# A change to a kernel

A Trainium2 kernel in raw Bass. Each change is traced through the code before it is run; then its result is given, and at the end why.

## The inputs

From the reference program:

~~~python
D_MODEL = 1024
BATCH = 1
SEQ = 256
DEPTH = 2
N_META = 16
D_RNN = D_MODEL
LRU_HEADS = 16
LRU_HEAD_DIM = D_RNN // LRU_HEADS
CONV_A = 4
LRU_C = 8.0
D_CONV = D_MODEL
CONV_B = 3
N_GROUPS = 4
EXPERTS_PER_GROUP = 8
N_EXPERTS = N_GROUPS * EXPERTS_PER_GROUP
TOP_K = 2
D_EXPERT = D_MODEL // 2
BLK = 128
N_MIXERS = 2
N_A_LAYERS = (DEPTH + 1) // 2
N_B_LAYERS = DEPTH // 2
ALPHA = (2.0 * DEPTH) ** 0.25
BETA = (8.0 * DEPTH) ** -0.25
LN_EPS = 1e-5
SSM_GROUP = 16
N_GROUPS_2 = D_MODEL // SSM_GROUP
SSM_STATE = 64
DT_MIN = 1e-3
DT_MAX = 1e-1
N_HEADS = 8
QK_NOPE = 128
QK_ROPE = 64
V_HEAD = 128
Q_LORA = 384
KV_LORA = 256
ROPE_THETA = 10000.0
Q_BLOCK = 128
SM_SCALE = (QK_NOPE + QK_ROPE) ** -0.5
NEG_INF = -1e30
D_FF = 4 * D_MODEL
N_A_LAYERS_2 = DEPTH // 2
N_B_LAYERS_2 = DEPTH - N_A_LAYERS_2
DN_ALPHA = (2 * DEPTH) ** 0.25
DN_BETA = (8 * DEPTH) ** -0.25
RMS_EPS = 1e-6
_drawn_inputs = setup_inputs
def setup_inputs(seed=0):
    out = dict(first_inputs(seed))
    for name, value in second_inputs(seed + 1).items():
        if name != "x":
            out[name + "_2"] = value
    return out
def setup_inputs(seed=0):
    import zlib
    import numpy as np
    out = dict(_drawn_inputs(seed))
    spreads = {}
    factors = {'lru_conv_b': 3.752,
     'lru_b_a': 8.0,
     'lru_b_i': 8.0,
     'moe_b_group': 8.0,
     'moe_b_expert': 7.02,
     'ssm_lam_re_2': 64.0,
     'ssm_lam_im_2': 45.768,
     'ssm_log_dt_2': 46.848,
     'ssm_b_re_2': 63.936,
     'ssm_b_im_2': 64.0,
     'ssm_c_re_2': 64.0,
     'ssm_c_im_2': 64.0,
     'kv_norm_g_2': 8.0,
     'q_norm_g_2': 8.0}
    for name, (base, spread) in spreads.items():
        noise = np.random.default_rng([zlib.crc32(name.encode()), seed]).standard_normal(out[name].shape)
        drawn = base * np.exp(spread * noise) if base else spread * noise
        out[name] = __import__('jax').numpy.asarray(drawn.astype(out[name].dtype))
    for name, factor in factors.items():
        out[name] = (out[name] * factor).astype(out[name].dtype)
    return out
~~~

## The kernel

This version passes the check below. Parts that the changes do not touch are left out, as marked.

~~~python
from contextlib import ExitStack
import math
import numpy as np
import concourse.bass as bass
from concourse import mybir
F32 = mybir.dt.float32
I32 = mybir.dt.int32
U32 = mybir.dt.uint32
ALU = mybir.AluOpType
ACT = mybir.ActivationFunctionType
AX = mybir.AxisListType
P = 128
D = 1024
DC = D // P
NMETA = 16
SEQ = 256
T = NMETA + SEQ
BLOCKS = [(0, NMETA), (NMETA, P), (NMETA + P, P)]
ALPHA = 4.0 ** 0.25
LN_EPS = 1e-5
RMS_EPS = 1e-6
NG, EPG = 4, 8
NE = NG * EPG
DE = D // 2
CAP = 32
ROUND_ROWS = NE * CAP
MAX_ROUNDS = -(-T // CAP)
SLOT = 4096
NSLOT = 6
# ... lines 30 to 43 left out
SG, SC, SS = 64, 16, 64
# ... lines 45 to 51 left out
BIG = 1.0e30
# ... lines 53 to 58 left out
def first_and_second_block(nc, a, out):
    tab_dram = nc.dram_tensor("s5_tables", [3, P, SLOT], F32).ap()
    ctx = ExitStack()
    with ctx:
# ... lines 63 to 69 left out
        def share(kind, counts):
            total = 0
            for name, n in counts:
                shared[name], base[name] = kind, total
                total += n
        for kind in ("var", "sd", "normed"):
            share(kind, [(f"{n}_{kind}", len(b)) for n, b in ln_blocks.items()])
        for kind in ("turned", "hT"):
            share(kind, [(f"x_{kind}", 6)] + [(f"{n}_{kind}", 2 * len(b)) for n, b in ln_blocks.items()])
        share("mixed", [(f"{n}_mixed", len(b)) for n, b in ln_blocks.items() if n.startswith("mix")])
        share("piece", [(f"{n}_piece", 7 if n.startswith("mlp") else 1) for n in ln_blocks if not n.startswith("ffn")])
# ... lines 81 to 93 stand in the diff
        share("ff_weights", [("sc_weights", SC_UNITS - 1), ("glu_weights", GLU_UNITS)] + [(f"ff_weights{l}", 8) for l in range(2)])
        share("ff_tokens", [("sc_tokens", 1), ("glu_tokens", 1)] + [(f"ff_tokens{l}", 1) for l in range(2)])
        share("dve_constants", [("par_ready", 1), ("lam", 1), ("soft", 1), ("p_half", 1), ("p_theta", 1), ("s5_coef", 1),
                                ("s5_x", 4), ("s5_same", 1), ("s5_shift", 1), ("s5_d", 1), ("maps_ready", 1),
                                ("rot_turns", 1), ("sel_ready", 1), ("s5_u_dve", 2), ("angles", 1)])
        share("act_constants", [("lam_exp", 1), ("p_dt", 1), ("p_tanh", 1), ("p_sin", 4), ("rot_abs", 1), ("rot_ready", 3), ("s5_u_act", 2), ("glu_sig", 4), ("a_tab", 3),
# ... lines 100 to 111 left out
        def S(name):
            name = shared.get(name, name)
            if name not in sems:
                sems[name] = nc.alloc_semaphore(name)
            return sems[name]
        def nth(name, count):
            return S(name), base.get(name, 0) + count
# ... lines 119 to 122 left out
        tmp_a = sb("tmp_a", [P, D])
        rowb = sb("rowb", [P, D])
        multi = sb("multi", [P, 3072])
        ident = sb("ident", [P, P])
        ones = sb("ones", [P, P])
        before = sb("before", [P, P])
# ... lines 129 to 131 left out
        iota_e = sb("iota_e", [P, P])
# ... lines 133 to 135 left out
        first_rows = sb("first_rows", [P, 1])
# ... lines 137 to 141 left out
        choices = sb("choices", [P, 3, 4])
        slots_left = sb("slots_left", [P, 3, 2])
# ... lines 144 to 148 left out
        ps = ctx.enter_context(nc.psum_tensor("ps", [P, 8, 512], F32))
# ... lines 150 to 163 left out
        one_hot = rowb[:, 0:3 * P].rearrange("p (b s) -> p b s", b=3)
        meta_w = [rowb[:, 384 + 64 * b:448 + 64 * b].rearrange("p (q t) -> p q t", q=4) for b in range(2)]
        silu = [rowb[:, 512 + 128 * b:640 + 128 * b] for b in range(2)]
        hid = [rowb[:, 768 + 128 * b:896 + 128 * b] for b in range(2)]
        quad_sum, meta_quads = rowb[:, 0:NMETA], multi[:, 2048:3072]
        y_out = [multi[:, 2048 + 256 * b:2304 + 256 * b] for b in range(2)]
        hidT = [multi[:, 2560 + 128 * b:2688 + 128 * b] for b in range(2)]
# ... lines 171 to 178 left out
        lw, lo = a["lru_w_in"][0], a["lru_w_out"][0]
# ... lines 180 to 215 left out
        place, turn, at = {}, {}, 0
        turns = [0] * NSLOT
        holder = [None] * NSLOT
        free_when = {}
        expert_slots, expert_turn, expert_free, expert_order = {}, {}, {}, {}
        def place_experts(l):
# ... lines 222 to 228 left out
            for e in range(NE):
                for kind in ("gate", "up", "down"):
                    if e == EXTRA or (e, kind) == (EARLY, "down"):
                        expert_slots[l, e, kind] = None
                        continue
                    turned = e if e < EXTRA else e - 1
                    s = sets[turned % 2][kind]
# ... lines 236 to 242 stand in the diff
                at += NSLOT // 2
            else:
                s = at % NSLOT
                place[name], turn[name] = s, turns[s]
                free_when[name], holder[s] = holder[s], over
                turns[s] += 1
                at += 1
# ... lines 250 to 266 left out
        def pair_part(j, first, n=1):
            bank, at = next((pair_bank[j % 4][i], row.index(first)) for i, row in enumerate(((2, 6, 1, 3), (4, 5, 7))) if first in row)
# ... lines 269 to 272 left out
        def first_sums(p_):
            at = (2048, 5120)[p_] if p_ < 2 else 8192 + 4096 * (p_ % 2)
# ... lines 275 to 328 left out
        HC = TC // 2
# ... lines 330 to 351 left out
        def sc_part(u, first, n=1):
# ... lines 353 to 362 left out
        xT = [region(DC * CAP * b, DC, CAP) for b in range(2)]
# ... lines 364 to 464 left out
        def by_row(x):
            return x.rearrange("p (i r) -> p r i", r=4)
        def picked_by_row(c, n):
            return ps[:, 6, 0:2 * P].rearrange("p (i c) -> p c i", c=DC)[:, c:c + n, :]
# ... lines 469 to 564 left out
        def _(pool):
            step = [0]
            def link(ins):
                step[0] += 1
                ins.then_inc(S("pool_step"), 1)
                pool.wait_ge(*nth("pool_step", step[0]))
# ... lines 571 to 583 left out
            for l in range(2):
# ... lines 585 to 588 left out
                pool.dma_start(b_route[0:1, l, 0:NG], a["moe_b_group"][l:l + 1, :]).then_inc(S("route_loaded"), 16)
# ... lines 590 to 651 left out
            for g in range(DC + 1):
                if g < DC:
# ... lines 654 to 658 left out
                    nc.gpsimd.tensor_tensor(v[:, 1], p1[:, 1], p2[:, 0], ALU.subtract).then_inc(S("s5_v"), 1)
# ... lines 660 to 675 left out
        def _(pe):
# ... lines 677 to 690 left out
            def project(name, c, bank, t0, n, sem_):
# ... lines 692 to 736 left out
            def rows_by_products(n, ready, first=4, order=((1, 0), (2, 0), (1, 1), (2, 1), (6, 0), (5, 0), (6, 1), (5, 1))):
                for i, j in order + ((3, 0), (3, 1), (7, 0), (7, 1), (4, 0), (4, 1)):
                    if i == 1:
                        slot_wait(pe, f"{pieces_of[n]}{j}")
                        pe.wait_ge(*nth(ready, (first, 8)[j]))
# ... lines 742 to 749 left out
                        mm.then_inc(S(f"{n}_piece"), 1)
            def gate_up(x, bank, gu, chunks=range(DC)):
                for k in chunks:
                    for q in range(4):
# ... lines 754 to 759 stand in the diff
                for k in range(4):
                    w = halves[k // 2].rearrange("p (k n) -> p k n", k=2)
                    for q in range(4):
                        mm = pe.matmul(ps[32 * q:32 * q + 32, bank, 0:256], hT_[:, 32 * k:32 * k + 32],
# ... lines 764 to 767 left out
            def dispatch(blocks, bank):
                for k in range(DC):
                    at = CAP * k
# ... lines 771 to 775 left out
            def pick_rows(l, blocks, e):
                for i, b in enumerate(blocks):
                    m = BLOCKS[b][1]
                    for q in range(4):
                        mm = pe.matmul(ps[32 * q:32 * q + 32, 6, 0:2 * P], one_hot[0:m, i, CAP * (e % GROUP):CAP * (e % GROUP) + CAP],
                                       hres[0:m, b, 2 * P * q:2 * P * q + 2 * P], start=(i == 0), stop=(i == len(blocks) - 1),
                                       skip_group_check=True)
                mm.then_inc(S(f"rows_picked{l}"), 1)
# ... lines 784 to 838 left out
            def keep_busy(n):
                for _ in range(n):
                    pe.matmul(ps[:, 5, 0:288], before[:, :], w_route[:, 1, :, :].rearrange("p k n -> p (k n)"), start=True, stop=True)
            def moe(l):
                blocks = moe_blocks[l]
                nb = len(blocks)
                def logits(i):
                    b = blocks[i]
                    t0, m = BLOCKS[b]
                    out_ = ps[0:m, 7, 36 * i:36 * i + 36]
                    for k in range(DC):
                        pe.matmul(out_, hT[:, k, t0:t0 + m], w_route[:, l, k, :], start=(k == 0 and b == 1), stop=False,
                                  skip_group_check=True)
                    return pe.matmul(out_, ones[0:1, 0:m], b_route[0:1, l, :], start=False, stop=(i == nb - 1),
                                     skip_group_check=True)
# ... lines 854 to 856 left out
                for i in range(nb):
                    transposes(f"mix{l}", blocks, f"mix{l}_normed", only=i)
                    if blocks[i] >= 1:
                        if blocks[i] == 1:
                            keep_busy(2 if l == 0 else 4)
                            pe.wait_ge(*nth(f"mix{l}_var", nb))
                        pe.wait_ge(*nth(f"mix{l}_hT", 2 * i + 2))
                        mm = logits(i)
                    if blocks[i] == 1:
                        if l == 0:
# ... lines 867 to 886 stand in the diff
                    for i, b in enumerate(blocks):
                        m = BLOCKS[b][1]
                        at = BLOCKS[b][0] - (0 if l == 0 else NMETA)
                        mm = pe.transpose(ps[0:4, 7, at:at + m], choices[0:m, i, :], ident[0:m, 0:m])
                    mm.then_inc(S(f"choices_turned{l}"), 1)
# ... lines 892 to 906 left out
                for e in range(NE):
                    b = e % 2
                    pe.wait_ge(*nth(f"xT_ready{l}", 1 if e == 0 else e + 2))
# ... lines 910 to 913 left out
                    if gate_ is None:
                        pe.wait_ge(*nth(f"extra_gu{l}", 32))
                        gu = extra_gu[l].rearrange("p (u k n) -> p k u n", u=2, k=DC)
                    else:
                        for kind in ("gate", "up"):
                            pe.wait_ge(loaded[expert_slots[l, e, kind]], (expert_turn[l, e, kind] + 1) * 16)
                        gu = pair(gate_)
                    if e >= 2:
                        pe.wait_ge(*nth(f"y_ready{l}", e - 1))
                    if e == 0:
# ... lines 924 to 932 stand in the diff
                        spread_choices()
                        rounds = pe.value_load(rounds_i[0:1, l:l + 1], min_val=1, max_val=MAX_ROUNDS)
                    if e >= 2:
                        weigh_in(e - 1)
                    if e in KEEP_AT:
                        keep_rows(KEEP_AT.index(e) + 1)
                    if 1 <= e and e + 1 < NE:
                        pe.wait_ge(*nth(f"one_hots{l}", (e + 1) // GROUP + 2))
# ... lines 941 to 944 left out
                        pe.wait_ge(*nth(f"xT_ready{l}", e + 2))
                        pick_rows(l, blocks, e + 1)
                    pe.wait_ge(*nth(f"hidT_ready{l}", e + 1))
# ... lines 948 to 950 left out
                    elif e == EXTRA:
                        pe.wait_ge(*nth("extra_down", 16 * (l + 1)))
                        last = halves_of(extra_down[l])
                    else:
# ... lines 955 to 960 stand in the diff
                    if l == 0 and e == META_AT:
                        pe.wait_ge(*nth("xT_ready0", META_AT + 3))
                        for c in range(DC):
                            mm = pe.transpose(ps[:, 6, NMETA * c:NMETA * c + NMETA], hres[0:NMETA, 0, P * c:P * c + P], ident[0:NMETA, 0:NMETA])
# ... lines 965 to 972 left out
                with pe.If(rounds > 1):
                    pe.wait_ge(*nth(f"y_ready{l}", NE))
                    with pe.Fori(1, rounds) as r:
                        with pe.Fori(0, NE) as e:
                            n = (r - 1) * NE + e
                            pe.wait_ge(*nth(f"more_slots{l}", n + 1))
                            dispatch(blocks, 6).then_inc(S(f"more_dispatched{l}"), 1)
                            pe.wait_ge(*nth(f"more_xT{l}", n + 1))
                            pe.wait_ge(*nth(f"more_loaded{l}", (n + 1) * 48))
                            gate_up(xT[0], 4, pair(0)).then_inc(S(f"more_gate_up{l}"), 1)
                            pe.wait_ge(*nth(f"more_hidT{l}", n + 1))
                            down(hidT[0], 4, halves_of(ring[:, 2, :])).then_inc(S(f"more_used{l}"), 1)
# ... lines 985 to 1052 left out
            pe.matmul(ps[:, 4, 0:NTAIL], ones[:, :], meta_acc[:, 0, :], start=True, stop=True).then_inc(S("meta_summed"), 1)
# ... lines 1054 to 1069 left out
            pe.matmul(ps[:, 5, 0:NTAIL], ones[:, :], meta_acc[:, 1, :], start=True, stop=True).then_inc(S("meta_squared"), 1)
# ... lines 1071 to 1375 left out
        def _(act):
            A = nc.scalar.activation
            step = [0]
            def link(ins):
                step[0] += 1
                ins.then_inc(S("act_step"), 1)
                act.wait_ge(*nth("act_step", step[0]))
            def evac_turned(n, blocks, bank=0, only=None):
                for i, b in enumerate(blocks):
# ... lines 1385 to 1387 left out
                    for h in range(2):
                        j = 2 * i + h
                        act.wait_ge(*nth(f"{n}_turned", j + 1))
                        if n == "ffn1":
                            A(hT[:, 4 * h:4 * h + 4, NMETA:T].rearrange("p m (k c) -> p m k c", k=CHUNK)[:, :, :, 32 * i:32 * i + 32],
                              ps[:, bank + j % 2, :].rearrange("p (m c k) -> p m k c", m=4, k=CHUNK), ACT.Copy).then_inc(S(f"{n}_hT"), 1)
# ... lines 1394 to 1449 left out
            def moe(l):
                blocks = moe_blocks[l]
# ... lines 1452 to 1462 left out
                evac_turned(f"mix{l}", blocks, only=nb - 1)
                act.wait_ge(*nth(f"glog{l}", 1))
                rt = tmp_a[:, :]
                A(rt[:, 16:16 + 4 * nb], rt[:, 0:4 * nb], ACT.Exp).then_inc(S(f"gexp{l}"), 1)
                act.wait_ge(*nth(f"vdiff{l}", 1))
# ... lines 1468 to 1474 stand in the diff
                        A(flat[:, 0:nt], ps[0:4, 7, 0:nt], ACT.Copy).then_inc(S(f"choices_flat{l}"), 1)
                    if e == 1:
                        act.wait_ge(*nth(f"choices_spread{l}", 1))
                        A(spread[:, :, 0:nt], ps[:, 0:4, 0:nt], ACT.Copy).then_inc(S(f"spread_out{l}"), 1)
# ... lines 1479 to 1486 left out
                with act.If(rounds > 1):
                    with act.Fori(1, rounds) as r:
                        with act.Fori(0, NE) as e:
# ... lines 1490 to 1494 left out
                            A(silu[0], ps[:, 4, 0:P], ACT.Silu).then_inc(S(f"more_silu{l}"), 1)
# ... lines 1496 to 1579 left out
            for b in range(2):
                for i, (bank, n, full, dst) in enumerate(((2, KVL, KVL + ROPE, ckv), (4, QL, QL, cq))):
                    act.wait_ge(*nth("latent", 2 * b + i + 1))
                    A(dst[:, b, :], ps[:, bank + b, 0:full], ACT.Copy).then_inc(S("latent_out"), 1)
# ... lines 1584 to 1634 left out
        def _(dve):
            V = nc.vector
            step = [0]
            def link(ins):
                step[0] += 1
                ins.then_inc(S("dve_step"), 1)
                dve.wait_ge(*nth("dve_step", step[0]))
# ... lines 1642 to 1705 left out
            def mix_norm(n):
                blocks = ln_blocks[n]
# ... lines 1708 to 1715 left out
            def one_hots(l, slots):
                nb = len(moe_blocks[l])
                for i in range(nb):
                    ins = V.tensor_scalar(one_hot[:, i, slots], iota_e[:, slots], slots_left[:, i, 0:1], None, ALU.is_equal)
                link(ins)
                for i in range(nb):
                    ins = V.scalar_tensor_tensor(out=one_hot[:, i, slots], in0=iota_e[:, slots], scalar=slots_left[:, i, 1:2],
                                                 in1=one_hot[:, i, slots], op0=ALU.is_equal, op1=ALU.add)
                ins.then_inc(S(f"one_hots{l}"), 1)
            def next_one_hots(l, g):
                nb = len(moe_blocks[l])
                dve.wait_ge(*nth(f"rows_picked{l}", GROUP * g))
                link(V.tensor_scalar(slots_left[:, 0:nb, :], slots_left[:, 0:nb, :], float(-P), None, ALU.add))
                one_hots(l, slice(0, P))
            def slot_weights(l, e):
                nt = T if l == 0 else SEQ
                w, u, at = weights_t[e % 2][:, 0:nt], weights_u[:, 0:nt], slot_ids[:, e:e + 1]
# ... lines 1733 to 1736 left out
                V.scalar_tensor_tensor(out=w, in0=spread[:, 0, 0:nt], scalar=at, in1=spread[:, 2, 0:nt], op0=ALU.is_equal, op1=ALU.mult)
                link(V.scalar_tensor_tensor(out=u, in0=spread[:, 1, 0:nt], scalar=at, in1=spread[:, 3, 0:nt],
                                            op0=ALU.is_equal, op1=ALU.mult))
                ins = V.tensor_tensor(w, w, u, ALU.add)
                if l == 0:
                    link(ins)
# ... lines 1743 to 1748 stand in the diff
                def v3(t, at, w):
                    return t[:, at:at + nb * w].rearrange("p (b w) -> p b w", b=nb)
                def both_of(t, at, w):
                    return t[:, at:at + 2 * nb * w].rearrange("p (k b w) -> p k b w", k=2, b=nb)
# ... lines 1753 to 1763 stand in the diff
                lo = ps[:, 7, 0:36 * nb].rearrange("p (b n) -> p b n", b=nb)
                def wide(x, w, n=nb):
                    return x.unsqueeze(2).to_broadcast([P, n, w])
                def down_from(w):
                    return from_end[:, NE - w:NE].unsqueeze(1).to_broadcast([P, nb, w])
                for r in range(4):
# ... lines 1770 to 1781 stand in the diff
                    V.scalar_tensor_tensor(out=em[:, j].rearrange("p (g e) -> p g e", g=NG),
                                           in0=pen[:, j].unsqueeze(2).to_broadcast([P, NG, EPG]), scalar=-BIG,
# ... lines 1784 to 1804 stand in the diff
                link(V.tensor_tensor(cmp8, wide(rk, MAX_ROUNDS - 1, 2 * nb),
                                     marks[:, :].unsqueeze(1).to_broadcast([P, 2 * nb, MAX_ROUNDS - 1]), ALU.is_ge))
                link(V.tensor_reduce(p2, cmp8, AX.X, ALU.add))
# ... lines 1808 to 1837 stand in the diff
                return pre[0:SG, i, :]
            def prep_coef():
                dve.wait_ge(*nth("p_dt", 1))
                link(V.tensor_scalar(pr(3), lr, dt, None, ALU.mult))
# ... lines 1842 to 1909 left out
            def prep_input(k):
                if k == 0:
                    dve.wait_ge(*nth("prep_out", 5))
                def wide(t):
                    return t.unsqueeze(2).to_broadcast([P, SG, SC])
# ... lines 1915 to 1926 left out
                def wide(t):
                    return t.unsqueeze(2).to_broadcast([P, ST, SC])
# ... lines 1929 to 1939 left out
            def s5_constants(e):
# ... lines 1941 to 1944 left out
                for n in TURNS_AT.get(e, ()):
# ... lines 1946 to 1955 left out
                    elif n in (10, 11):
                        dve.wait_ge(*nth("prep_turned", n + 1))
                        for h in range(2):
                            r = slice(64 * h, 64 * h + 64)
                            ins = V.tensor_copy(tab_t[r, 16 * (n - 10):16 * (n - 10) + 16, 3 * SC:4 * SC],
                                                ps[r, 6, :].rearrange("p (t e c) -> p t e c", t=16, e=2)[:, :, h, :])
                        ins.then_inc(S("prep_out"), 1)
# ... lines 1963 to 1971 left out
                if e == 16:
# ... lines 1973 to 1975 left out
                    V.tensor_copy(spread_ch.rearrange("p (e k c) -> p e k c", e=2, k=4),
                                  same_ch.rearrange("p (e c) -> p e c", e=2).unsqueeze(2).to_broadcast([P, 2, 4, SC])).then_inc(S("s5_same"), 1)
                if e == 17:
                    link(V.memset(shifted, 0.0))
                    for k in range(1, 4):
                        ins = V.tensor_copy(shifted[:, k - 1, :].rearrange("p (e n) -> p e n", e=2)[:, :, 0:64 - SC * k],
                                            ident[:, :].rearrange("p (e n) -> p e n", e=2)[:, :, SC * k:64])
                    ins.then_inc(S("s5_shift"), 1)
# ... lines 1984 to 1988 left out
            def rotations(e):
                iota_w = iota_c.unsqueeze(1).to_broadcast([P, ST, NCH])
                def wide(i):
                    return phase[:, i, :].unsqueeze(2).to_broadcast([P, ST, NCH])
# ... lines 1993 to 2009 left out
                if e == 13:
# ... lines 2011 to 2016 left out
                    for k in range(CHUNK):
                        ins = V.tensor_copy(eight[:, k, :, k, :], fold_ch.rearrange("p (e c) -> p e c", e=2))
                    ins.then_inc(S("sel_ready"), 1)
            def moe(l):
                blocks = moe_blocks[l]
                mix_norm(f"mix{l}")
                route(l)
                for e in range(NE):
                    b = e % 2
                    if e >= 2:
# ... lines 2027 to 2038 stand in the diff
                            slot_weights(l, first)
                    dve.wait_ge(*nth(f"down{l}", e + 1))
                    V.tensor_copy(y_out[b], ps[:, 4 + b, 0:256]).then_inc(S(f"y_ready{l}"), 1)
# ... lines 2042 to 2048 left out
                with dve.If(rounds > 1):
                    nb, nt = len(blocks), T if l == 0 else SEQ
                    w, u, at = weights_t[0][:, 0:nt], weights_u[:, 0:nt], slot_ids[:, NE:NE + 1]
                    dve.wait_ge(*nth(f"combined{l}", NE))
                    V.tensor_scalar(slots_left[:, 0:nb, :], slots_left[:, 0:nb, :], float(-P), None, ALU.add)
                    V.tensor_scalar(at, slot_ids[:, 0:1], float(ROUND_ROWS), None, ALU.add).then_inc(S(f"more_at{l}"), 1)
                    with dve.Fori(1, rounds) as r:
                        with dve.Fori(0, NE) as e:
                            n = (r - 1) * NE + e
                            dve.wait_ge(*nth(f"more_at{l}", n + 1))
                            for i in range(nb):
                                ins = V.tensor_scalar(one_hot[:, i, 0:CAP], iota_e[:, 0:CAP], slots_left[:, i, 0:1], None, ALU.is_equal)
                            ins.then_inc(S(f"more_firsts{l}"), 1)
                            dve.wait_ge(*nth(f"more_firsts{l}", n + 1))
                            for i in range(nb):
                                ins = V.scalar_tensor_tensor(out=one_hot[:, i, 0:CAP], in0=iota_e[:, 0:CAP], scalar=slots_left[:, i, 1:2],
                                                             in1=one_hot[:, i, 0:CAP], op0=ALU.is_equal, op1=ALU.add)
                            ins.then_inc(S(f"more_slots{l}"), 1)
                            V.scalar_tensor_tensor(out=w, in0=spread[:, 0, 0:nt], scalar=at, in1=spread[:, 2, 0:nt],
                                                   op0=ALU.is_equal, op1=ALU.mult)
                            V.scalar_tensor_tensor(out=u, in0=spread[:, 1, 0:nt], scalar=at, in1=spread[:, 3, 0:nt],
                                                   op0=ALU.is_equal, op1=ALU.mult).then_inc(S(f"more_halves{l}"), 1)
# ... lines 2071 to 2077 left out
                            V.tensor_tensor(hid[0], silu[0], ps[:, 4, P:2 * P], ALU.mult).then_inc(S(f"more_hid{l}"), 1)
                            dve.wait_ge(*nth(f"more_hid{l}", n + 1))
                            V.transpose(hidT[0].rearrange("p (r s) -> p r s", r=4), by_row(hid[0])).then_inc(S(f"more_hidT{l}"), 1)
# ... lines 2081 to 2083 left out
                            V.tensor_scalar(at, at, float(CAP), None, ALU.add).then_inc(S(f"more_at{l}"), 1)
# ... lines 2085 to 2087 left out
                if l == 0:
                    V_x = meta_x.rearrange("p (q h) t -> p h q t", h=2)
                    tail = slice(NMETA - NTAIL, NMETA)
                    for h in range(2):
                        ins = V.scalar_tensor_tensor(out=V_x[:, h], in0=meta_h[:, :, :].rearrange("p (q h) t -> p h q t", h=2)[:, h, :, tail],
# ... lines 2093 to 2095 left out
                    V.tensor_reduce(meta_acc[:, 0, :], meta_x.rearrange("p c t -> p t c"), AX.X, ALU.add).then_inc(S("meta_sum"), 1)
                for i, b in enumerate((1, 2)):
# ... lines 2098 to 2107 left out
                    if l == 0 and i == 0:
# ... lines 2109 to 2113 left out
                        V.tensor_reduce(meta_acc[:, 1, :], meta_x.rearrange("p c t -> p t c"), AX.X, ALU.add).then_inc(S("meta_square"), 1)
# ... lines 2115 to 2134 left out
            ins.then_inc(S("ident"), 1)
# ... lines 2136 to 2183 left out
            for m in range(DC):
# ... lines 2185 to 2191 left out
                ins.then_inc(S("lru_conv"), 1)
# ... lines 2193 to 2197 left out
            V.tensor_scalar(quad_sum, iota_e[:, 0:NMETA], slot_ids[:, NE:NE + 1], None, ALU.is_equal).then_inc(S("quad_sum"), 1)
# ... lines 2199 to 2220 left out
            def sc_joined(u):
# ... lines 2222 to 2228 left out
                V.tensor_tensor(both[:, :, HC:TC], one(sc_u[:, 1]), two_(sc_part(u, 4, 2)), ALU.add).then_inc(S("sc_joined"), 1)
# ... lines 2230 to 2516 left out
~~~

## The check

Each version is built for the chip and then run in the instruction-level simulator with its race detector on. The run must end, and the outputs must be finite and agree with the reference within bounds. A version can fail by a data race, a semaphore race, a deadlock, NaN or inf, wrong values, a read of memory that it has not written, or a refusal by the build. The simulator fills memory that was never written with NaN and refuses most reads of bytes that still belong to an earlier tile. The race detector takes semaphore waits and drains, with what follows from them, as order. Queue order serves between TensorE's matmuls and transposes, except in the row-tile case below; on another engine it does not order a compute instruction's write after an earlier compute instruction's read, whatever the distance. It also counts as data races, when nothing orders them, two engines on one PSUM bank and 32-partition quadrant, reads included; two matmuls from different row tiles of one tiling mode into one bank and quadrant; and two Pool instructions in which different Q7 cores both read or both write the same 16 partitions, the cores being counted from each operand's start partition. A wait on an engine's compute instruction covers its earlier compute instructions. Most reads of SBUF or PSUM bytes last written under another tensor's name are refused, padding included.

## Change 1, to the kernel above

~~~diff
--- before.py
+++ after.py
@@ -81,13 +81,13 @@
         share("products", [(f"{n}_products", 7) for n in ("s5", "mlp0", "mla", "mlp1")])
         share("sums", [(f"{n}_sums", k) for n, k in (("s5", 2), ("mlp0", 8), ("mla", 2), ("mlp1", 8))])
         for kind in ("gate_up", "silu", "hidT_ready", "down", "y_ready", "weights_in_slots", "combined"):
-            share(kind, [(f"{kind}{l}", NE) for l in range(2)])
+            share(kind, [(f"{kind}{l}", NE + (kind == "gate_up")) for l in range(2)])
         share("one_hots", [(f"one_hots{l}", NGRP + 1) for l in range(2)])
         share("rows_picked", [(f"rows_picked{l}", NE) for l in range(2)])
         share("xT_ready", [(f"xT_ready{l}", NE + 1) for l in range(2)])
         for kind in ("logits", "choice", "ranks", "totals", "glog", "gexp", "vdiff", "vexp", "choices_ready",
                      "choices_turned", "choices_flat", "choices_spread", "spread_out", "rounds_known"):
-            share(kind, [(f"{kind}{l}", 1) for l in range(2)])
+            share(kind, [(f"{kind}{l}", 2 if kind in ("choice", "ranks") else 1) for l in range(2)])
         share("masked", [(f"masked{l}", 3 - l) for l in range(2)])
         for kind in ("ff_pair", "ff_copied", "ff_sq"):
             share(kind, [(f"{kind}{l}", NPAIR) for l in range(2)])
@@ -236,7 +236,7 @@
                     expert_slots[l, e, kind] = s
                     expert_turn[l, e, kind], turns[s] = turns[s], turns[s] + 1
                     expert_free[l, e, kind] = holder[s]
-                    holder[s] = (("down" if kind == "down" else "gate_up") + str(l), e + 1)
+                    holder[s] = (f"down{l}", e + 1) if kind == "down" else (f"gate_up{l}", 1 if (e, kind) == (0, "gate") else e + 2)
         for name, _, over in plan:
             if name.startswith("experts"):
                 place_experts(int(name[-1]))
@@ -754,6 +754,13 @@
                         mm = pe.matmul(ps[32 * q:32 * q + 32, bank, 0:256].rearrange("p (u n) -> p u n", u=2),
                                        x[:, k, :], gu[:, k, :, P * q:P * q + P], start=(k == 0), stop=(k == DC - 1))
                 return mm
+            def gate_or_up(x, bank, gu, u, chunks):
+                for k in chunks:
+                    for q in range(4):
+                        mm = pe.matmul(ps[32 * q:32 * q + 32, bank, P * u:P * u + P], x[:, k % 2, k // 2, :],
+                                       gu[:, k, u, 2 * P * (q // 2):2 * P * (q // 2) + 2 * P].rearrange("p (n r) -> p r n", r=2)[:, q % 2, :],
+                                       start=(k == 0), stop=(k == DC - 1))
+                return mm
             def pair(g):
                 return ring[:, g:g + 2, :].rearrange("p u (k n) -> p k u n", k=DC)
             def down(hT_, bank, halves):
@@ -867,20 +874,24 @@
                             logits(0)
                         keep_busy(0 if l == 0 else 1)
                 mm.then_inc(S(f"logits{l}"), 1)
-                keep_busy(8 if l == 0 else 7)
+                def running_ranks(out_, o, w):
+                    for d_ in range(nb):
+                        mm = pe.matmul(out_[:, w * d_:w * nb], (before if d_ == 0 else ones)[:, :], o[:, 0:w * (nb - d_)],
+                                       start=(d_ == 0), stop=(d_ == nb - 1), skip_group_check=True)
+                    mm.then_inc(S(f"ranks{l}"), 1)
+                keep_busy(1)
                 pe.wait_ge(*nth(f"choice{l}", 1))
-                o = rowb[:, 800:800 + 32 * nb]
-                for d_ in range(nb):
-                    mm = pe.matmul(ps[:, 6, 32 * d_:32 * nb], (before if d_ == 0 else ones)[:, :], o[:, 0:32 * (nb - d_)],
-                                   start=(d_ == 0), stop=(d_ == nb - 1), skip_group_check=True)
-                mm.then_inc(S(f"ranks{l}"), 1)
-                for j in range(nb):
-                    mm = pe.matmul(ps[:, 7, P:P + 32], ones[:, :], o[:, 32 * j:32 * j + 32], start=(j == 0), stop=(j == nb - 1),
-                                   skip_group_check=True)
-                mm.then_inc(S(f"totals{l}"), 1)
-                keep_busy(4)
+                running_ranks(ps[:, 4, 384:384 + nb], tmp_a[:, 64:64 + nb], 1)
                 pe.wait_ge(*nth(f"one_hots{l}", 1))
                 pick_rows(l, blocks, 0)
+                def all_ranks():
+                    pe.wait_ge(*nth(f"choice{l}", 2))
+                    o = rowb[:, 800:800 + 32 * nb]
+                    running_ranks(ps[:, 6, 0:32 * nb], o, 32)
+                    for j in range(nb):
+                        mm = pe.matmul(ps[:, 7, P:P + 32], ones[:, :], o[:, 32 * j:32 * j + 32], start=(j == 0), stop=(j == nb - 1),
+                                       skip_group_check=True)
+                    mm.then_inc(S(f"totals{l}"), 1)
                 def turn_choices():
                     pe.wait_ge(*nth(f"choices_ready{l}", 1))
                     pe.wait_ge(*nth(f"rounds_known{l}", 1))
@@ -924,9 +935,7 @@
                         gate_up(xT[0], 4, gu, range(0, DC // 2))
                         pe.wait_ge(*nth(f"xT_ready{l}", 2))
                         gate_up(xT[0], 4, gu, range(DC // 2, DC)).then_inc(S(f"gate_up{l}"), 1)
-                        pe.wait_ge(*nth(f"one_hots{l}", 2))
-                        pick_rows(l, blocks, 1)
-                        turn_choices()
+                        all_ranks()
                     else:
                         gate_up(xT[b], 4 + b, gu).then_inc(S(f"gate_up{l}"), 1)
                     if e == 1:
@@ -955,6 +964,10 @@
                         pe.wait_ge(loaded[down_], (expert_turn[l, e, "down"] + 1) * 16)
                         last = halves_of(ring[:, down_, :])
                     down(hidT[b], 4 + b, last).then_inc(S(f"down{l}"), 1)
+                    if e == 0:
+                        pe.wait_ge(*nth(f"one_hots{l}", 2))
+                        pick_rows(l, blocks, 1)
+                        turn_choices()
                     if e == 1:
                         pe.wait_ge(*nth(f"spread_out{l}", 1))
                         weigh_in(0)
@@ -1468,7 +1481,7 @@
                 A(rt[:, 36:36 + nb], rt[:, 32:32 + nb], ACT.Exp).then_inc(S(f"vexp{l}"), 1)
                 for e in range(NE):
                     b = e % 2
-                    act.wait_ge(*nth(f"gate_up{l}", e + 1))
+                    act.wait_ge(*nth(f"gate_up{l}", e + 2))
                     A(silu[b], ps[:, 4 + b, 0:P], ACT.Silu).then_inc(S(f"silu{l}"), 1)
                     if e == 0:
                         act.wait_ge(*nth(f"choices_turned{l}", 1))
@@ -1743,6 +1756,14 @@
                     ins = V.tensor_tensor(meta_w[e % 2], w[:, 0:NMETA].unsqueeze(1).to_broadcast([P, 4, NMETA]),
                                           quarter[:, 0:4].unsqueeze(2).to_broadcast([P, 4, NMETA]), ALU.mult)
                 ins.then_inc(S(f"weights_in_slots{l}"), 1)
+            def inner_rows(l, e):
+                b = e % 2
+                dve.wait_ge(*nth(f"silu{l}", e + 1))
+                link(V.tensor_tensor(hid[b], silu[b], ps[:, 4 + b, P:2 * P], ALU.mult))
+                V.transpose(hidT[b].rearrange("p (r s) -> p r s", r=4), by_row(hid[b])).then_inc(S(f"hidT_ready{l}"), 1)
+            def turn_rows(l, e):
+                dve.wait_ge(*nth(f"rows_picked{l}", e + 1))
+                V.transpose(xT[e % 2], picked_by_row(0, DC)).then_inc(S(f"xT_ready{l}"), 1)
             def route(l):
                 nb = len(moe_blocks[l])
                 rt, rb = tmp_a[:, :], rowb[:, :]
@@ -1753,11 +1774,12 @@
                 glog, gm = v3(rt, 0, NG), rt[:, 12:12 + nb]
                 gexp, vdiff, vexp = v3(rt, 16, NG), rt[:, 32:32 + nb], rt[:, 36:36 + nb]
                 gsum, gidx, pen = rt[:, 40:40 + nb], rt[:, 44:44 + nb], v3(rt, 48, NG)
-                v1, v2, p1 = (rt[:, 64 + 4 * j:64 + 4 * j + nb] for j in range(3))
+                p1, largest = rt[:, 72:72 + nb], v3(rt, 176, 8)
+                first, far, leads = (rt[:, at:at + nb] for at in (64, 68, 84))
                 cmax, nround, fl = rt[:, 96:97], rt[:, 97:98], rt[:, 100:108]
                 ix, rk, p2 = (rt[:, at:at + 2 * nb] for at in (112, 120, 128))
                 from_end = rt[:, 136:168]
-                em, ind = v3(rb, 0, NE), v3(rb, 96, NE)
+                em, at_least, own = v3(rb, 0, NE), both_of(rb, 384, NE), v3(rt, 256, NE)
                 o12 = both_of(rb, 192, NE)
                 both = v3(rb, 800, NE)
                 picked, cmp8 = both_of(rb, 384, NE), rb[:, 576:576 + 16 * nb].rearrange("p (b w) -> p b w", w=MAX_ROUNDS - 1)
@@ -1770,12 +1792,33 @@
                     V.tensor_copy(picks[:, r, :], ident[0:4, r:r + 1].to_broadcast([4, P]))
                 dve.wait_ge(*nth(f"mix{l}_normed", nb))
                 link(V.tensor_scalar(from_end, iota_e[:, 0:NE], -1.0, float(NE), ALU.mult, ALU.add))
+                ins = V.tensor_copy(own, down_from(NE))
+                if nb == 3:
+                    link(ins)
+                    link(V.tensor_scalar(own[:, 0], own[:, 0], 1.0, None, ALU.add))
+                    link(V.tensor_scalar(own[:, 0], own[:, 0], first_rows[:, 0:1], None, ALU.mult))
+                    V.tensor_scalar(own[:, 0], own[:, 0], -1.0, None, ALU.add)
                 dve.wait_ge(*nth(f"logits{l}", 1))
+                for j in range(nb):
+                    V.max(out=largest[:, j], in_=lo[:, j, NG:NG + EPG])
                 link(V.tensor_reduce(gm, lo[:, :, 0:NG], AX.X, ALU.max))
+                V.tensor_tensor(leads, lo[:, :, 0], gm, ALU.is_ge)
+                link(V.tensor_tensor(first, lo[:, :, NG], largest[:, :, 1], ALU.is_ge))
+                if nb == 3:
+                    V.scalar_tensor_tensor(out=first[:, 0:1], in0=leads[:, 0:1], scalar=first_rows[:, 0:1], in1=first[:, 0:1],
+                                           op0=ALU.mult, op1=ALU.mult)
+                rest = slice(nb - 2, nb)
+                V.tensor_tensor(first[:, rest], first[:, rest], leads[:, rest], ALU.mult).then_inc(S(f"choice{l}"), 1)
+                dve.wait_ge(*nth(f"choice{l}", 1))
+                link(V.tensor_scalar(far, first, -float(P), float(P), ALU.mult, ALU.add))
                 V.tensor_tensor(glog, lo[:, :, 0:NG], wide(gm, NG), ALU.subtract).then_inc(S(f"glog{l}"), 1)
                 dve.wait_ge(*nth(f"glog{l}", 1))
-                link(V.tensor_scalar(pen, glog, 0.0, None, ALU.is_ge))
-                link(V.tensor_tensor(pen, pen, down_from(NG), ALU.mult))
+                link(V.scalar_tensor_tensor(out=pen, in0=glog, scalar=0.0, in1=down_from(NG), op0=ALU.is_ge, op1=ALU.mult))
+                dve.wait_ge(*nth(f"ranks{l}", 1))
+                for i in range(nb):
+                    ins = V.scalar_tensor_tensor(out=one_hot[:, i, 0:CAP], in0=ps[:, 4, 384 + i:385 + i].to_broadcast([P, CAP]),
+                                                 scalar=far[:, i:i + 1], in1=iota_e[:, 0:CAP], op0=ALU.add, op1=ALU.is_equal)
+                ins.then_inc(S(f"one_hots{l}"), 1)
                 link(V.tensor_reduce(gidx, pen, AX.X, ALU.max))
                 link(V.tensor_tensor(pen, down_from(NG), wide(gidx, NG), ALU.not_equal))
                 for j in range(nb):
@@ -1784,21 +1827,40 @@
                                            in1=lo[:, j, NG:NG + NE].rearrange("p (g e) -> p g e", g=NG),
                                            op0=ALU.mult, op1=ALU.add).then_inc(S(f"masked{l}"), 1)
                 dve.wait_ge(*nth(f"masked{l}", nb))
-                for k, v in enumerate((v1, v2)):
-                    o, x = o12[:, k], ix[:, nb * k:nb * k + nb]
-                    link(V.tensor_reduce(v, em, AX.X, ALU.max))
-                    link(V.tensor_tensor(ind, em, wide(v, NE), ALU.is_ge))
-                    link(V.tensor_tensor(ind, ind, down_from(NE), ALU.mult))
-                    link(V.tensor_reduce(x, ind, AX.X, ALU.max))
-                    link(V.tensor_tensor(o, down_from(NE), wide(x, NE), ALU.is_equal))
-                    if k == 0:
-                        link(V.scalar_tensor_tensor(out=em, in0=o, scalar=-3.0 * BIG, in1=em, op0=ALU.mult, op1=ALU.add))
-                if nb == 3:
-                    link(V.tensor_scalar(o12[:, :, 0], o12[:, :, 0], first_rows[:, 0:1], None, ALU.mult))
+                x1, x2 = ix[:, 0:nb], ix[:, nb:2 * nb]
+                for j in range(nb):
+                    ins = V.max(out=largest[:, j], in_=em[:, j])
+                link(ins)
+                for k in range(2):
+                    for j in range(nb):
+                        ins = V.scalar_tensor_tensor(out=at_least[:, k, j], in0=em[:, j], scalar=largest[:, j, k:k + 1],
+                                                     in1=from_end, op0=ALU.is_ge, op1=ALU.mult)
+                link(ins)
+                dve.wait_ge(*nth(f"rows_picked{l}", 1))
+                for c in (0, DC // 2):
+                    V.transpose(xT[0][:, c:c + DC // 2, :], picked_by_row(c, DC // 2)).then_inc(S(f"xT_ready{l}"), 1)
+                link(V.tensor_reduce(x1, at_least[:, 0], AX.X, ALU.max))
+                for j in range(nb):
+                    ins = V.scalar_tensor_tensor(out=at_least[:, 1, j], in0=from_end, scalar=ix[:, j:j + 1],
+                                                 in1=at_least[:, 1, j], op0=ALU.not_equal, op1=ALU.mult)
+                V.tensor_tensor(o12[:, 0], own, wide(x1, NE), ALU.is_equal)
+                V.tensor_tensor(vdiff, largest[:, :, 1], largest[:, :, 0], ALU.subtract).then_inc(S(f"vdiff{l}"), 1)
+                dve.wait_ge(*nth(f"vdiff{l}", 1))
+                link(V.tensor_reduce(x2, at_least[:, 1], AX.X, ALU.max))
+                link(V.tensor_tensor(o12[:, 1], own, wide(x2, NE), ALU.is_equal))
                 V.tensor_tensor(both, o12[:, 0], o12[:, 1], ALU.add).then_inc(S(f"choice{l}"), 1)
-                V.tensor_tensor(vdiff, v2, v1, ALU.subtract).then_inc(S(f"vdiff{l}"), 1)
                 link(V.tensor_scalar(ix, ix, -float(CAP), float(ROUND_ROWS), ALU.mult, ALU.add))
-                dve.wait_ge(*nth(f"ranks{l}", 1))
+                dve.wait_ge(*nth(f"gexp{l}", 1))
+                link(V.tensor_reduce(gsum, gexp, AX.X, ALU.add))
+                link(V.reciprocal(gsum, gsum))
+                dve.wait_ge(*nth(f"vexp{l}", 1))
+                link(V.tensor_scalar(p1, vexp, 1.0, None, ALU.add))
+                link(V.reciprocal(p1, p1))
+                link(V.tensor_tensor(p1, p1, gsum, ALU.mult))
+                V.tensor_copy(choices[:, 0:nb, 2], p1)
+                V.tensor_tensor(choices[:, 0:nb, 3], p1, vexp, ALU.mult)
+                inner_rows(l, 0)
+                dve.wait_ge(*nth(f"ranks{l}", 2))
                 rank = ps[:, 6, 0:32 * nb].rearrange("p (b e) -> p b e", b=nb).unsqueeze(1).to_broadcast([P, 2, nb, NE])
                 link(V.tensor_tensor(picked, o12, rank, ALU.mult))
                 link(V.tensor_reduce(rk, picked.rearrange("p k b e -> p (k b) e"), AX.X, ALU.add))
@@ -1808,30 +1870,15 @@
                 link(V.scalar_tensor_tensor(out=rk, in0=p2, scalar=float(ROUND_ROWS - CAP), in1=rk, op0=ALU.mult, op1=ALU.add))
                 link(V.tensor_tensor(slots_left[:, 0:nb, :].rearrange("p b k -> p k b"), rk.rearrange("p (k b) -> p k b", k=2),
                                      ix.rearrange("p (k b) -> p k b", k=2), ALU.add))
-                link(V.tensor_tensor(picked, iota_e[:, 0:CAP].unsqueeze(1).unsqueeze(1).to_broadcast([P, 2, nb, CAP]),
-                                     slots_left[:, 0:nb, :].rearrange("p b k -> p k b").unsqueeze(3).to_broadcast([P, 2, nb, CAP]),
-                                     ALU.is_equal))
-                V.tensor_tensor(one_hot[:, 0:nb, 0:CAP], picked[:, 0], picked[:, 1], ALU.add).then_inc(S(f"one_hots{l}"), 1)
                 one_hots(l, slice(CAP, P))
-                V.tensor_copy(choices[:, 0:nb, 0:2], slots_left[:, 0:nb, :])
-                dve.wait_ge(*nth(f"gexp{l}", 1))
-                link(V.tensor_reduce(gsum, gexp, AX.X, ALU.add))
-                link(V.reciprocal(gsum, gsum))
-                dve.wait_ge(*nth(f"rows_picked{l}", 1))
-                for c in (0, DC // 2):
-                    V.transpose(xT[0][:, c:c + DC // 2, :], picked_by_row(c, DC // 2)).then_inc(S(f"xT_ready{l}"), 1)
-                dve.wait_ge(*nth(f"vexp{l}", 1))
-                link(V.tensor_scalar(p1, vexp, 1.0, None, ALU.add))
-                link(V.reciprocal(p1, p1))
-                link(V.tensor_tensor(p1, p1, gsum, ALU.mult))
-                V.tensor_copy(choices[:, 0:nb, 2], p1)
-                V.tensor_tensor(choices[:, 0:nb, 3], p1, vexp, ALU.mult).then_inc(S(f"choices_ready{l}"), 1)
+                V.tensor_copy(choices[:, 0:nb, 0:2], slots_left[:, 0:nb, :]).then_inc(S(f"choices_ready{l}"), 1)
                 dve.wait_ge(*nth(f"totals{l}", 1))
                 link(V.tensor_reduce(cmax, ps[:, 7, P:P + 32], AX.X, ALU.max))
                 link(V.tensor_scalar(fl, marks[:, :], cmax, None, ALU.is_lt))
                 link(V.tensor_reduce(nround, fl, AX.X, ALU.add))
                 link(V.tensor_scalar(nround, nround, 1.0, None, ALU.add))
                 V.tensor_copy(rounds_i[0:1, l:l + 1], nround[0:1, :]).then_inc(S(f"rounds_known{l}"), 1)
+                turn_rows(l, 1)
             lr, li = pre[0:SG, 0, :], pre[0:SG, 1, :]
             dt = pre[0:SG, 2, 1:2]
             def pr(i):
@@ -2027,12 +2074,10 @@
                         slot_weights(l, e)
                     if e % GROUP == GROUP - 1 and e + 1 < NE:
                         next_one_hots(l, (e + 1) // GROUP)
-                    dve.wait_ge(*nth(f"silu{l}", e + 1))
-                    link(V.tensor_tensor(hid[b], silu[b], ps[:, 4 + b, P:2 * P], ALU.mult))
-                    V.transpose(hidT[b].rearrange("p (r s) -> p r s", r=4), by_row(hid[b])).then_inc(S(f"hidT_ready{l}"), 1)
-                    if e + 1 < NE:
-                        dve.wait_ge(*nth(f"rows_picked{l}", e + 2))
-                        V.transpose(xT[(e + 1) % 2], picked_by_row(0, DC)).then_inc(S(f"xT_ready{l}"), 1)
+                    if e > 0:
+                        inner_rows(l, e)
+                        if e + 1 < NE:
+                            turn_rows(l, e + 1)
                     if e == 1:
                         dve.wait_ge(*nth(f"spread_out{l}", 1))
                         for first in range(2):
~~~

### Trace

1. Hunks in order.
 - Shares: `gate_up` gets NE+1 = 33 counts per layer; `choice` and `ranks` get 2.
 - `holder[s]`: ring slots are freed at `gate_up` count 1 for expert 0's gate, otherwise e+2.
 - PE: new `gate_or_up`. An early `running_ranks` goes into bank 4, columns 384 on, from `tmp_a[:, 64:64 + nb]`. The full ranks and totals move into `all_ranks`. `pick_rows(l, blocks, 1)` and `turn_choices()` move behind expert 0's down.
 - ACT: the wait before Silu becomes `gate_up` e + 2.
 - DVE: new `inner_rows` and `turn_rows`; `route` is reordered with V.max, `first`, `far`, `own` and `at_least`; the first `CAP` columns of `one_hot` are written early; in `moe` the two helpers run for e > 0.

2. Share counts. Layer 0 now has base 0 and layer 1 base 33 for `gate_up`. `choice` has two increments per layer in `route`: after `first`, and after `both`. `ranks` also has two: the call in `moe`, and the one in `all_ranks`. These agree. The `gate_up` total is counted in step 8.

3. Is the early choice written before PE reads it? DVE writes `first` at rt 64 on, and its last write increments `choice`. The `rest` slice for nb = 3 is 1:3, disjoint from column 0, which `scalar_tensor_tensor` writes without a link. For nb = 2 it is 0:2, with no other writer after the link. `leads` is covered by the link on the following `first` instruction. PE waits `choice` 1, and a wait covers the engine's earlier instructions. The read at `tmp_a[:, 64:64 + nb]` is ordered.

4. New operands. `far` (68 on), `leads` (84 on), `p1` (72 on), `largest` (176 to 200 for nb = 3) and `own` (256 to 352) lie apart from `from_end` (136 to 168). `own` in block 0 becomes (from_end + 1) * first_rows - 1, so an absent row gives -1 and matches no x. Each step of it but the last is linked, and the later links before `o12` cover that last one. `ps[:, 4, 384 + i:385 + i]` is the only PSUM input of its instruction, so the Trainium skill's limit of one PSUM tensor input for VectorE (PSUM page) is kept.

5. Bank 4: DVE reads the early ranks there, and PE's first `gate_up` writes bank 4 columns 0:256. PE waits `xT_ready` 1 before it, and DVE raises that after the `one_hot` writes, with links between. Ordered. Who used bank 4 before the early ranks is partly in left-out lines; nothing is concluded from that.

6. Are the early one-hots still intact when PE picks rows? The buffer is
`one_hot = rowb[:, 0:3 * P].rearrange("p (b s) -> p b s", b=3)`,
so `one_hot[:, 0, 0:CAP]` is `rowb[:, 0:32]`. Indices 1 and 2 are columns 128:160 and 256:288. In `route`, `rb = rowb[:, :]` and `em = v3(rb, 0, NE)`, which is `rowb[:, 0:96]` for nb = 3. Thus `em[:, 0]` is `rowb[:, 0:32]`, exactly the bytes of the first one-hot.
 - DVE order for l = 0: wait `ranks0` 1, write the three `one_hot[:, i, 0:CAP]`, increment `one_hots0`, then `gidx`, then `pen`, then the loop with `V.scalar_tensor_tensor(out=em[:, j]...`, j = 0, 1, 2, each incrementing `masked0`.
 - PE order: `pe.wait_ge(*nth(f"one_hots{l}", 1))`, then `pick_rows(l, blocks, 0)`, whose matmuls with i = 0 read `one_hot[0:m, 0, 0:32]`, and only the last matmul increments `rows_picked0`.
 - The DVE wait `dve.wait_ge(*nth(f"rows_picked{l}", 1))` stands after the `em` writes, after V.max and after `at_least`. Between the `one_hots` increment and the `em[:, 0]` write the only waits are links on DVE's own `dve_step`.
 So nothing orders PE's read of `rowb[0:m, 0:32]` against DVE's write of `rowb[:, 0:32]`. The old code wrote `one_hot` after the last use of `em`, so the overlay was harmless there. For l = 1 (nb = 2) the same 32 columns coincide. This is a data race on every schedule; if DVE gets ahead, PE also selects with masked logits in place of ones.

7. The other overlays. `o12` is 192:384 and covers one_hot index 2 at 256:288, but its first write follows the `rows_picked` wait. `at_least` is 384:576, outside `one_hot`. `one_hots(l, slice(CAP, P))` writes 32:128, 160:256 and 288:384 after `em` and `o12` are consumed, with links between. The next `pick_rows` waits `one_hots` 2. Bank 6: `all_ranks` waits `choice` 2, which DVE raises after the two `xT[0]` transposes that read bank 6, so that is ordered. Only the `em` overlay stays open.

8. Does `gate_up` reach e + 2? On PE at e = 0 the printed lines are still `gate_up(xT[0], 4, gu, range(0, DC // 2))` without an increment, then the second half with one increment. `gate_or_up` is defined, and the diff calls it nowhere. After e = 0 the count is 1. ACT at e = 0 waits for 2. PE continues through `all_ranks` and then waits `hidT_ready0` 1. DVE raises that in `inner_rows(0, 0)`, after waiting `silu0` 1, which ACT gives only after `gate_up` 2. PE's second increment belongs to expert 1, after this wait. The three engines wait in a ring: a hang, also certain.

9. Which comes first? Both `pick_rows` for expert 0 and the `em` writes are issued and executed ahead of the ring. PE needs `rows_picked` and `xT_ready` before the expert-0 matmuls, and DVE has written `em` before it comes to `inner_rows`. Neither access depends on the hanging wait. Hence the conflicting pair occurs in layer 0 before the engines stall.

10. Forecast: two faults, both independent of timing. The unordered read and write of `rowb[:, 0:32]` is met first, since both of its accesses run before the stall. The stall on `gate_up0` 2 would follow in the same `moe(0)`, and is what would be seen if races were reported only for a run that ends. The version should fail, most likely as a data race.

Verdict before the run: it fails with a data race (chance of passing: 2 in 100).

### Result

The version failed with a data race.

~~~text
RaceCondition: Single-core race (core 0)
WRITE(rowb) without proper synchronization with prior op READ(rowb) which is PE instruction #303, but this WRITE is only synchronized with PE instructions through #299.
Prior Instruction I-1262 :  PE Matmult out=[dt.float32@ps_set+396288:[[4096, 32], [1, 256]]] in=[dt.float32@hres_set+768:[[3072, 16], [1, 256]], dt.float32@rowb_set:[[1024, 16], [1, 32]]] start_tensor_calc=True stop_tensor_calc=False tile_size=(32, 32) tile_position=(0, 96) 
Current Instruction I-10879 : DVE TensorScalarPtr wait:S[dve_step]>=116 out=[dt.float32@rowb_set:[[1024, 128], [1, 32]]] in=[dt.float32@tmp_a_set+48:[[1024, 128], [1, 4], [0, 8]], -1000000000000000000000000000000, dt.float32@ps_set+3588:[[4096, 128], [1, 32]]] op0=AluOpType.mult reverse0=False op1=AluOpType.add reverse1=False apply_transpose=False is_tensor_scalar_addr=False is_scalar_tensor_tensor=True is_tensor_tensor_scan=False negate_second_output=False  update:S[masked]++1
~~~

## Trying a fix

Step 6: DVE's I-10879 writes `em[:, 0]` over `one_hot` while PE #303 reads it; #299 is PE's synchronized limit. Step 8's unsupplied `gate_up` count also needs removal. Likewise `at_least` meets `silu[0]` at 512:576, and `hid[0]` meets `o` at 800:896: free columns and `totals` must separate them.

~~~diff
--- before.py
+++ after.py
@@ -82,5 +82,5 @@
         share("sums", [(f"{n}_sums", k) for n, k in (("s5", 2), ("mlp0", 8), ("mla", 2), ("mlp1", 8))])
         for kind in ("gate_up", "silu", "hidT_ready", "down", "y_ready", "weights_in_slots", "combined"):
-            share(kind, [(f"{kind}{l}", NE + (kind == "gate_up")) for l in range(2)])
+            share(kind, [(f"{kind}{l}", NE) for l in range(2)])
         share("one_hots", [(f"one_hots{l}", NGRP + 1) for l in range(2)])
         share("rows_picked", [(f"rows_picked{l}", NE) for l in range(2)])
@@ -237,5 +237,5 @@
                     expert_turn[l, e, kind], turns[s] = turns[s], turns[s] + 1
                     expert_free[l, e, kind] = holder[s]
-                    holder[s] = (f"down{l}", e + 1) if kind == "down" else (f"gate_up{l}", 1 if (e, kind) == (0, "gate") else e + 2)
+                    holder[s] = (f"down{l}", e + 1) if kind == "down" else (f"gate_up{l}", e + 1)
         for name, _, over in plan:
             if name.startswith("experts"):
@@ -1482,5 +1482,5 @@
                 for e in range(NE):
                     b = e % 2
-                    act.wait_ge(*nth(f"gate_up{l}", e + 2))
+                    act.wait_ge(*nth(f"gate_up{l}", e + 1))
                     A(silu[b], ps[:, 4 + b, 0:P], ACT.Silu).then_inc(S(f"silu{l}"), 1)
                     if e == 0:
@@ -1780,5 +1780,5 @@
                 ix, rk, p2 = (rt[:, at:at + 2 * nb] for at in (112, 120, 128))
                 from_end = rt[:, 136:168]
-                em, at_least, own = v3(rb, 0, NE), both_of(rb, 384, NE), v3(rt, 256, NE)
+                em, at_least, own = v3(rb, 32, NE), both_of(rb, 288, NE), v3(rt, 256, NE)
                 o12 = both_of(rb, 192, NE)
                 both = v3(rb, 800, NE)
@@ -1860,4 +1860,5 @@
                 V.tensor_copy(choices[:, 0:nb, 2], p1)
                 V.tensor_tensor(choices[:, 0:nb, 3], p1, vexp, ALU.mult)
+                dve.wait_ge(*nth(f"totals{l}", 1))
                 inner_rows(l, 0)
                 dve.wait_ge(*nth(f"ranks{l}", 2))
~~~

`em` at 32:128 misses the early one-hots, and `at_least` at 288:480 misses them and `silu[0]`; both are consumed before reuse. `totals` orders the reads of `o` before `hid[0]`, without a ring, since `all_ranks` precedes the `hidT_ready` wait. One increment per expert matches 32 counts. The remaining risk is left-out use of bank 4 or `tmp_a`, or a numerical slip in the new routing. Chance of passing: 77 in 100.

The patched version passed the check.

The pass confirms the patched version as a whole on the simulator; it was not run on a chip, and no run tested one hunk alone. Moving the views cures the overlaps of `em` with the one-hots and of `at_least` with `silu[0]`. The overlap of `hid[0]` with `o` stays, and the `totals` wait before `inner_rows(l, 0)` orders it; moving `o` and `both` to free columns would be another way. The patch also takes back the second `gate_up` count, which no printed call supplied. Expert 0's gate slot is released at count 1 in both versions, and `gate_or_up` stays uncalled.

## Why change 1 failed

The rule that decides the case, from the Trainium skill's overview page, is that engines run in parallel and are ordered only through semaphores. Two engines' uses of views of one buffer need such an order wherever their columns meet on shared partitions and one of the uses is a write. Before the change, DVE built the first one-hots only after `em` had been consumed, so the shared columns were never live for PE while `em` was written. A chip would be exposed too: if DVE gets ahead, PE picks rows with masked logits.

The count has its own rule: a wait for a count needs that many increments ahead of it that do not themselves depend on the waiter getting past that wait. The original ACT wait asked for e + 1, which expert 0's one increment met.

The trace in hindsight. Step 6 decided it, with the right columns, engines and missing wait.

Step 1's "otherwise e+2" holds for the gate and up slots only; a down slot is still freed at `down` count e + 1.

Step 7 does not list two further overlays: `silu[0]` (512:640) meets `at_least` (384:576 in layer 0), and `hid[0]` (768:896) meets `both` (800:896 in layer 0). In the failing version both writes sit behind ACT's wait for `gate_up` 2. PE's second increment comes after `all_ranks`, so that wait would order them if it could be met. With the wait set back to e + 1, as in the patch, and nothing else added, the code orders neither; no run showed them alone.

Step 8's hang on `gate_up` 2 is borne out by the code but was not run. The patched version takes that count back and ran to its end. Step 5 left the earlier use of bank 4 to unprinted lines; the pass settles that for the checker only.

To carry over. When a write is moved earlier in a kernel whose scratch views overlay one buffer, list the column range of every view written between the new place and the consumer's completion wait, and check that each overlapping write stands behind that wait or is ordered after the read in some other way.
